# A change to a kernel

A Trainium2 kernel in raw Bass. Each change is traced through the code before it is run; then its result is given, and at the end why.

## The inputs

From the reference program:

~~~python
D_MODEL = 1024
BATCH = 1
SEQ = 256
DEPTH = 1
DEC_BATCH = 8
DEC_SEQ = 8
PAST_LEN = 2048
PAGE_SIZE = 128
N_MEM = 256
D_A = D_MODEL // 2
CONV_A = 3
D_B = D_MODEL // 2
CONV_B = 31
N_XHEADS = 4
XHEAD_DIM = D_MODEL // 8
D_X = N_XHEADS * XHEAD_DIM
N_BRANCH = 3
D_IN = 3 * D_A + 2 * D_B + D_X + N_BRANCH * D_MODEL
N_EXPERTS = 32
TOP_K = 4
D_FF = D_MODEL
SWIGLU_LIMIT = 7.0
SWIGLU_ALPHA = 1.702
MOE_BLOCK = 128
EPS = 1e-5
kernel_name = 'hybrid_gatedconv_conformer_memxattn_moe_step'
_drawn_inputs = setup_inputs
def setup_inputs(seed: int = 0) -> dict:
    key = jax.random.key(seed)
    ks = jax.random.split(key, 40)
    D = D_MODEL
    L = DEPTH
    def nrm(k, shape, scale):
        return scale * jax.random.normal(k, shape, jnp.float32)
    return {
        'x_prompt': nrm(ks[0], (BATCH, SEQ, D), 1.0),
        'x_sample': nrm(ks[1], (DEC_BATCH, DEC_SEQ, D), 1.0),
        'mem_prompt': nrm(ks[2], (BATCH, N_MEM, D), 1.0),
        'state_conv_a': nrm(ks[3], (L, DEC_BATCH, CONV_A - 1, D_A), 1.0),
        'state_conv_b': nrm(ks[4], (L, DEC_BATCH, CONV_B - 1, D_B), 0.5),
        'cache_mem_k': nrm(ks[5], (L, DEC_BATCH, N_MEM, N_XHEADS, XHEAD_DIM), 1.0),
        'cache_mem_v': nrm(ks[6], (L, DEC_BATCH, N_MEM, N_XHEADS, XHEAD_DIM), 1.0),
        'norm_mix': 1.0 + nrm(ks[7], (L, D), 0.02),
        'w_in': nrm(ks[8], (L, D, D_IN), D ** -0.5),
        'w_conv_a': nrm(ks[9], (L, CONV_A, D_A), CONV_A ** -0.5),
        'w_out_a': nrm(ks[10], (L, D_A, D), D_A ** -0.5),
        'w_conv_b': nrm(ks[11], (L, CONV_B, D_B), CONV_B ** -0.5),
        'b_conv_b': nrm(ks[12], (L, D_B), 0.02),
        'ln_conv_b_g': 1.0 + nrm(ks[13], (L, D_B), 0.02),
        'ln_conv_b_b': nrm(ks[14], (L, D_B), 0.02),
        'w_out_b': nrm(ks[15], (L, D_B, D), D_B ** -0.5),
        'norm_mem': 1.0 + nrm(ks[16], (L, D), 0.02),
        'w_mem_kv': nrm(ks[17], (L, D, 2 * D_X), D ** -0.5),
        'w_out_x': nrm(ks[18], (L, D_X, D), D_X ** -0.5),
        'w_o': nrm(ks[19], (L, D, D), D ** -0.5),
        'norm_ffn': 1.0 + nrm(ks[20], (L, D), 0.02),
        'w_router': nrm(ks[21], (L, D, N_EXPERTS), D ** -0.5),
        'b_router': nrm(ks[22], (L, N_EXPERTS), 0.01),
        'w_gu': nrm(ks[23], (L, N_EXPERTS, D, 2 * D_FF), D ** -0.5),
        'b_gu': nrm(ks[24], (L, N_EXPERTS, 2 * D_FF), 0.01),
        'w_dn': nrm(ks[25], (L, N_EXPERTS, D_FF, D), D_FF ** -0.5),
        'b_dn': nrm(ks[26], (L, N_EXPERTS, D), 0.01),
        'norm_final': 1.0 + nrm(ks[27], (D,), 0.02),
    }
def setup_inputs(seed=0):
    import zlib
    import numpy as np
    out = dict(_drawn_inputs(seed))
    spreads = {}
    factors = {'ln_conv_b_b': 2.735,
     'norm_mem': 2.854,
     'b_router': 3.011,
     'b_gu': 8.0,
     'b_dn': 8.0,
     'norm_final': 9.64,
     'ln_conv_b_g': 2.717}
    for name, (base, spread) in spreads.items():
        noise = np.random.default_rng([zlib.crc32(name.encode()), seed]).standard_normal(out[name].shape)
        drawn = base * np.exp(spread * noise) if base else spread * noise
        out[name] = __import__('jax').numpy.asarray(drawn.astype(out[name].dtype))
    for name, factor in factors.items():
        out[name] = (out[name] * factor).astype(out[name].dtype)
    return out
~~~

## The kernel

This version passes the check below. Parts that the changes do not touch are left out, as marked.

~~~python
import concourse.bass as bass
from concourse import mybir
from contextlib import ExitStack
F32 = mybir.dt.float32
I32 = mybir.dt.int32
U32 = mybir.dt.uint32
ALU = mybir.AluOpType
ACT = mybir.ActivationFunctionType
AX = mybir.AxisListType
P = 128
D = 1024
KT = D // P
SEQ = 256
NS, LS = 8, 8
T = SEQ + NS * LS
TT = 3
ROWS = [P, P, T - 2 * P]
CH = 512
CT = CH // P
CA, CB = 3, 31
HEADS, HD = 4, 128
MEM = 256
# ... lines 23 to 25 left out
SLOTS = 6
# ... lines 27 to 30 left out
PADA, PADB = CA - 1, CB - 1
EXTA = PADA + SEQ + NS * (PADA + LS)
EXTB = PADB + SEQ + NS * (PADB + LS)
CHUNKS = ["val", "gate", "c", "h", "k", "v", "q", "b",
# ... lines 35 to 47 left out
def slot_of(n):
    return n % SLOTS
# ... lines 50 to 78 left out
def program(nc, a, o, ctx):
    def sb(name, shape, dt=F32):
        return ctx.enter_context(nc.sbuf_tensor(name, shape, dt))
    def sem(name):
        return ctx.enter_context(nc.semaphore(name))
    ring = sb("ring", [P, SLOTS, 4096])
    XX = sb("XX", [P, 2 * TT, D])
    X, XN = XX[:, 0:TT, :], XX[:, TT:2 * TT, :]
    arena = sb("arena", [P, 19872])
    PS = ctx.enter_context(nc.psum_tensor("PS", [P, 8, 512], F32))
    def view(at, *dims):
        n = 1
        for d in dims:
            n *= d
        v = arena[:, at:at + n]
        names = "abcdef"[:len(dims)]
        if len(dims) > 1:
            v = v.rearrange(f"p ({' '.join(names)}) -> p {' '.join(names)}",
                            **{names[i]: dims[i] for i in range(1, len(dims))})
        return v
    hT = view(0, KT, T)
    extB = view(2560, CT, EXTB)
    convB = view(4920, CT, T)
    extA = view(6200, CT, EXTA)
    convA = view(7552, CT, T)
    QW = T + 24
    qT = view(8832, HEADS, QW)
    stA = view(8832, CH)
    rowsW = view(8832 + 512, CH)
    merged = view(10208, KT, T)
    memx = view(10208, 2, D)
    sq = view(10208, CT, T)
    rs = view(10208 + CT * T, T)
    memT = view(12768, KT, MEM)
    probs = view(12768, KT, MEM)
    kvn = view(14816, 2, 2, 512)
    kT = view(16864, HEADS, MEM)
# ... lines 116 to 132 stand in the diff
    top = view(9312, TT, 8)
    idxf = view(9336, TT, 8)
    idxu = view(9360, TT, 8).bitcast(U32)
    M = view(9384, TT, NE)
# ... lines 137 to 160 left out
    spare = [view(10208, 2 * D), view(12768, 2 * D)]
    entries = view(16352, TT, TOPK, 2, NE)
    junk2 = view(8192, D)
    GT = XN[:, 1, 0:T]
    bdn = XN[:, 1, 512:D]
# ... lines 166 to 169 left out
    XG = [view(15328, D), view(18400, D)]
# ... lines 171 to 173 left out
    nffnB = view(18400, D)
    hotw = [sb("hotw", [P, TT, P])[:], view(14816, TT, P)]
    W = [sb("W", [P, 2, T])[:], XN[:, 0, 0:2 * T].rearrange("p (b t) -> p b t", b=2)]
    final = X
# ... lines 178 to 180 left out
    before = sb("before", [P, P])
# ... lines 182 to 186 left out
    CW = sb("CW", [P, CT, CA + CB + 3])
# ... lines 188 to 198 left out
    def zA(ct=slice(None)):
        return extA[:, ct, PADA + SEQ:EXTA].rearrange("p c (s l) -> p c s l", s=NS) if isinstance(ct, slice) \
            else extA[:, ct, PADA + SEQ:EXTA].rearrange("p (s l) -> p s l", s=NS)
    def zB(ct=slice(None)):
        return extB[:, ct, PADB + SEQ:EXTB].rearrange("p c (s l) -> p c s l", s=NS) if isinstance(ct, slice) \
# ... lines 204 to 211 stand in the diff
    x_normed, mem_normed = sem("x_normed"), sem("mem_normed")
    xt_done, xt_read, mt_done, mt_read = sem("xt_done"), sem("xt_read"), sem("mt_done"), sem("mt_read")
    xt_read_high, first_moved = sem("xt_read_high"), sem("first_moved")
    st_in_done, st_in_read = sem("st_in_done"), sem("st_in_read")
    z_done, z_read, pool_mul = sem("z_done"), sem("z_read"), sem("pool_mul")
    kv_done, kv_read, kt_done, kt_read = sem("kv_done"), sem("kv_read"), sem("kt_done"), sem("kt_read")
    so_packed, so_done, so_read = sem("so_packed"), sem("so_done"), sem("so_read")
    dve_chain, act_chain = sem("dve_chain"), sem("act_chain")
    convb_done, conva_done = sem("convb_done"), sem("conva_done")
    conv_summed, sq_summed = sem("conv_summed"), sem("sq_summed")
    mean_done, centred, squared, var_done, ln_std, ln_scaled, branchB = (
        sem(s) for s in ("mean_done", "centred", "squared", "var_done", "ln_std", "ln_scaled", "branchB"))
# ... lines 224 to 230 stand in the diff
        sem(s) for s in ("ffn_sq", "ffn_normed", "ht_done", "ht_read", "logits_done"))
    top_ready, exp4, masks_ready, pos_done, cnt_done, cnt_ready, hot_ready = (
        sem(s) for s in ("top_ready", "exp4", "masks_ready", "pos_done", "cnt_done", "cnt_ready", "hot_ready"))
    first_done, wr_ready = sem("first_done"), sem("wr_ready")
    nffn_in, bias_in, h_out = (sem(s) for s in ("nffn_in", "bias_in", "h_out"))
    gates_ready, summed = (sem(s) for s in ("gates_ready", "summed"))
    bdn_in, dense_ready, gt_done, gt_ready, bd_done, bd_added = (
        sem(s) for s in ("bdn_in", "dense_ready", "gt_done", "gt_ready", "bd_done", "bd_added"))
    yr_in = [sem(f"yr_in{i}") for i in range(TOPK)]
    fin_in, fin_out = sem("fin_in"), sem("fin_out")
    zeroed, hot_made, w_turned, w_copied = sem("zeroed"), sem("hot_made"), sem("w_turned"), sem("w_copied")
# ... lines 242 to 244 left out
    main = {s: sem(s) for s in names}
    bonus_in = sem("bonus_in")
    first_half = sem("first_half")
    h_rows = nc.dram_tensor("h_rows", (T, D), F32, kind="Internal").ap()
    y_rows = nc.dram_tensor("y_rows", (TOPK * T, D), F32, kind="Internal").ap()
    y_half = y_rows.rearrange("r (h c) -> (r h) c", h=2)
    b_gu = a["b_gu"][0].rearrange("e (g h n) -> e g h n", g=2, h=2)
    w_in = a["w_in"][0].rearrange("(p k) n -> p k n", p=P)
    w_kv = a["w_mem_kv"][0].rearrange("(p k) n -> p k n", p=P)
# ... lines 254 to 261 stand in the diff
        return ring[:, slot_of(n), :].rearrange("p (k n) -> p k n", k=k)
    def room(s):
        return ring[:, s, :] if s < SLOTS else ring_low[:, s - SLOTS, :]
# ... lines 265 to 272 stand in the diff
        if tt < 2:
            return PS[:, 6 + half, :].rearrange("p (k t) -> p k t", k=4)
        return PS[:, 2 + half, 0:256].rearrange("p (k t) -> p k t", k=4)
    def moe_loaded(m):
        s = moe_slot(m)
        return loaded[s] if s < SLOTS else low_in[s - SLOTS]
# ... lines 279 to 283 left out
    def _(sp):
        sp.dma_start(X[:, 0, :], x_p[:, 0, :]).then_inc(x_rows[0], 16)
        sp.dma_start(X[:, 1, :], x_p[:, 1, :]).then_inc(x_rows[1], 16)
        sp.dma_start(X[0:ROWS[2], 2, :], x_s).then_inc(x_rows[2], 16)
        def mixer_chunk(n):
            name = CHUNKS[n]
            if n >= SLOTS:
                sp.wait_ge(*used_up[CHUNKS[n - SLOTS]])
            if n == 0:
# ... lines 293 to 295 left out
                sp.dma_start(slot(n, KT)[:, :, 256:512], half).then_inc(loaded[slot_of(n)], 16)
            elif name in ZCOL:
                sp.dma_start(slot(n, KT), w_in[:, :, ZCOL[name]:ZCOL[name] + 512]).then_inc(loaded[slot_of(n)], 16)
            elif name in ("k", "v"):
                c = 512 * (name == "v")
                sp.dma_start(slot(n, KT), w_kv[:, :, c:c + 512]).then_inc(loaded[slot_of(n)], 16)
            elif name[0] == "o":
                w = a["w_out_" + name[1].lower()][0].rearrange("(t p) n -> p t n", p=P)
# ... lines 304 to 312 stand in the diff
        used_up = {name: (z_done, 4 * (i + 1)) for i, name in enumerate(("val", "gate", "c", "h", "q", "b"))}
        used_up |= {"k": (kv_done, 2), "v": (kv_done, 4), "s0": (o_done, HEADS + 2), "s1": (o_done, HEADS + 4),
                    "s2": (o_done, HEADS + 6), "s3": (o_done, HEADS + 8), "wo0": (wo_done, 3), "wo1": (wo_done, 3)}
        for i, b in enumerate("ABX"):
            used_up |= {f"g{b}0": (y_done, 8 * i + 4), f"g{b}1": (y_done, 8 * i + 8), f"o{b}": (y_done, 8 * i + 8)}
        for n in range(NMIX):
            mixer_chunk(n)
            if CHUNKS[n] == "gate":
                sp.dma_start(memx[:], a["mem_prompt"][0].rearrange("(t p) d -> p t d", p=P)).then_inc(mem_in, 16)
            if CHUNKS[n] == "gB0":
# ... lines 323 to 325 left out
                    .then_inc(zeroed, 16)
            if CHUNKS[n] == "gA0":
                sp.wait_ge(kv_read, 4)
# ... lines 329 to 345 stand in the diff
                return sp.dma_start(moe_ring(m, 2), wgu[e, :, 2 * c:2 * c + 2, :])
            return sp.dma_start(moe_ring(m, 4), wdn[e, c - 4])
        def free(v, m):
# ... lines 349 to 352 left out
        for i in range(RING):
            m = RINGED[i]
            if moe_slot(m) < SLOTS:
                sp.wait_ge(*used_up[CHUNKS[NMIX - SLOTS + (i if i < 4 else i - 2)]])
# ... lines 357 to 368 left out
        def over_stream(w):
# ... lines 370 to 373 left out
            for i, m in enumerate(RINGED):
# ... lines 375 to 387 left out
        y_p = o["y_prompt"][0].rearrange("(t p) d -> p t d", p=P)
        for tt in range(2):
            sp.wait_ge(fin_out, tt + 1)
# ... lines 391 to 397 stand in the diff
        nc.gpsimd.memset(before[:], 1.0)
        nc.gpsimd.memset(eps[:], EPS)
        nc.gpsimd.memset(onesC[:], 1.0 / CH)
# ... lines 401 to 420 left out
        nc.gpsimd.memset(extA[:, :, 0:PADA], 0.0)
        nc.gpsimd.memset(extB[:, :, 0:PADB], 0.0).then_inc(consts, 1)
        def product(j, dst_p, dst_s, k):
            pool.wait_ge(z_read, j + 1)
            t = tmp[:, j % 2, :]
            nc.gpsimd.tensor_tensor(dst_p, dst_p, t[:, 0:SEQ], ALU.mult)
            nc.gpsimd.tensor_tensor(dst_s, dst_s, t[:, SEQ:T].rearrange("p (s l) -> p s l", s=NS), ALU.mult) \
                .then_inc(pool_mul, 1)
        for ct in range(CT):
            product(4 + ct, extB[:, ct, PADB:PADB + SEQ], zB(ct)[:, :, PADB:], ct)
        for ct in range(CT):
# ... lines 432 to 439 stand in the diff
        def gather(v, e):
            if NE * v + e > 1:
                pool.wait_ge(main["xt_turned"], NE * v + e - 1)
# ... lines 443 to 470 left out
        pool.wait_ge(small_in, 16 * 9)
# ... lines 472 to 497 left out
    def _(act):
        act.dma_start(nmix[:], a["norm_mix"][0].rearrange("(p k) -> p k", p=P)).then_inc(nmix_in, 16)
        act.dma_start(nmem[:], a["norm_mem"][0].rearrange("(p k) -> p k", p=P)).then_inc(small_in, 16)
        act.dma_start(rowsW[0:CB, :], a["w_conv_b"][0]).then_inc(small_in, 16)
        act.dma_start(rowsW[WA:WA + CA, :], a["w_conv_a"][0]).then_inc(small_in, 16)
        act.dma_start(rowsW[BB:BB + 1, :], a["b_conv_b"]).then_inc(small_in, 16)
        act.dma_start(rowsW[LG:LG + 1, :], a["ln_conv_b_g"]).then_inc(small_in, 16)
        act.dma_start(rowsW[LB:LB + 1, :], a["ln_conv_b_b"]).then_inc(small_in, 16)
# ... lines 506 to 512 left out
        for tt in range(TT):
# ... lines 514 to 516 left out
            nc.scalar.activation(ss[0:r, tt:tt + 1], ss[0:r, tt:tt + 1], ACT.Sqrt, bias=eps[0:r, :],
                                 scale=1.0 / D).then_inc(ffn_sq, 1)
        for tt in range(TT):
            r = ROWS[tt]
            act.wait_ge(xt_done, 2 * tt + 2)
            if tt == 0:
                act.wait_ge(nmix_in, 16)
            for k in range(4, 8):
                last = nc.scalar.activation(hT[:, k, tt * P:tt * P + r], PS[:, 2 * tt + 1, (k - 4) * r:(k - 3) * r], ACT.Copy,
                                            scale=nmix[:, k:k + 1])
            last.then_inc(xt_read_high, 1)
        act.dma_start(wr[:], a["w_router"][0].rearrange("(p k) e -> p k e", p=P)).then_inc(small_in, 16)
        act.dma_start(nffn[:], a["norm_ffn"][0].rearrange("(p k) -> p k", p=P)).then_inc(small_in, 16)
        act.dma_start(br[:], a["b_router"].partition_broadcast(P)).then_inc(small_in, 16)
        act.dma_start(stA[0:NS * PADA, :], a["state_conv_a"][0].rearrange("s r c -> (s r) c")).then_inc(state_in, 16)
        for i in range(2):
            act.dma_start(stB[0:4 * PADB, i, :],
                          a["state_conv_b"][0, 4 * i:4 * i + 4].rearrange("s r c -> (s r) c")).then_inc(state_in, 16)
        def mem_norm():
            act.wait_ge(mem_in, 16)
            for mt in range(2):
                link(nc.scalar.activation(junk[:], memx[:, mt, :], ACT.Square, accum_out=ss[:, 3 + mt:4 + mt]))
            nc.scalar.activation(ss[:, 3:5], ss[:, 3:5], ACT.Sqrt, bias=eps[:], scale=1.0 / D).then_inc(ffn_sq, 1)
        def mem_turned(ks):
            act.wait_ge(small_in, 16 * 9)
            for k in ks:
                act.wait_ge(mt_done, k + 1)
                nc.scalar.activation(memT[:, k, :], PS[:, 4 + k % 4, 0:MEM], ACT.Copy, scale=nmem[:, k:k + 1]) \
# ... lines 545 to 551 left out
        def split(dst_p, dst_s, z):
            nc.scalar.activation(dst_p, z[:, 0:SEQ], ACT.Copy)
            return nc.scalar.activation(dst_s, z[:, SEQ:T].rearrange("p (s l) -> p s l", s=NS), ACT.Copy)
# ... lines 555 to 559 left out
        for ct in range(CT):
            j, z = z_tile()
            split(extB[:, ct, PADB:PADB + SEQ], zB(ct)[:, :, PADB:], z).then_inc(z_read, 1)
            if ct == 1:
                mem_norm()
        for ct in range(CT):
# ... lines 566 to 568 left out
        for ct in range(CT):
            j, z = z_tile()
            split(extA[:, ct, PADA:PADA + SEQ], zA(ct)[:, :, PADA:], z).then_inc(z_read, 1)
        for ct in range(CT):
            to_tmp(ACT.Copy, (pool_mul, 4 + ct - 1))
        for i in range(4):
            act.wait_ge(kv_done, i + 1)
            nc.scalar.activation(kvn[:, i % 2, i // 2, :], PS[:, 4 + i, :], ACT.Copy).then_inc(kv_read, 1)
        for i in range(2):
# ... lines 578 to 587 stand in the diff
            nc.scalar.activation(qT[:, h, 0:T], z, ACT.Copy).then_inc(z_read, 1)
        def b_tile(ct):
            to_tmp(ACT.Copy, (pool_mul, 8 + max(ct - 1, 0)))
        def exps(i, units, psum, dst):
            for u in range(units):
                last = nc.scalar.activation(dst[:, u, :], psum[:, u * MEM:(u + 1) * MEM], ACT.Exp,
# ... lines 594 to 598 left out
        def prompt_pt(h):
# ... lines 600 to 602 left out
            nc.scalar.activation(pT[:, h % 2].rearrange("p m t -> p (m t)"), PS[:, 4 + h, :], ACT.Copy) \
# ... lines 604 to 625 left out
        for ct in range(CT):
            nc.scalar.activation(convB[:, ct, :], convB[:, ct, :], ACT.Silu, bias=CW[:, ct, LB:LB + 1],
                                 scale=CW[:, ct, LG:LG + 1]).then_inc(branchB, 1)
        def gate_tile(g):
# ... lines 630 to 640 stand in the diff
            act.wait_ge(pt_done, i - 1)
            exps(i, 1, PS[:, 6, :], probs[:, s % 2:s % 2 + 1, :])
        def sample_pt(s):
            i = HEADS + s
            act.wait_ge(pt_done, i + 1)
            act.wait_ge(o_done, i - 1)
            nc.scalar.activation(pT[:, s % 2].rearrange("p m t -> p (m t)")[:, 0:MEM], PS[:, 7, 0:MEM], ACT.Copy) \
                .then_inc(pt_read, 1)
        for g in range(16):
# ... lines 650 to 656 stand in the diff
                sample_exp(s)
        gate_tile(16)
        sample_pt(NS - 1)
# ... lines 660 to 669 left out
        def norm(tt):
            r = ROWS[tt]
            act.wait_ge(x2_ready, tt + 1)
            link(nc.scalar.activation(junk2[0:r, :], X[0:r, tt, :], ACT.Square, accum_out=ss[0:r, tt:tt + 1]))
            nc.scalar.activation(ss[0:r, tt:tt + 1], ss[0:r, tt:tt + 1], ACT.Sqrt, bias=eps[0:r, :],
                                 scale=1.0 / D).then_inc(ffn_sq, 1)
        def turned(tt):
            r = ROWS[tt]
            for half in range(2) if tt == 2 else (1,):
                act.wait_ge(ht_done, 2 * tt + half + 1)
                nc.scalar.activation(h2T[:, tt % 2, 4 * half:4 * half + 4, 0:r], turn_half(tt, half), ACT.Copy) \
# ... lines 681 to 693 left out
        def move_tokens(v, e):
            act.wait_ge(main["xt_turned"], NE * v + e + 1)
            if e == 1:
                nc.scalar.activation(xT[:, 0:4, :].rearrange("p k t -> p (k t)"), PS[:, 6, :], ACT.Copy) \
                    .then_inc(main["xT_half"], 1)
                nc.scalar.activation(xT[:, 4:8, :].rearrange("p k t -> p (k t)"), PS[:, 7, :], ACT.Copy) \
                    .then_inc(main["xT_ready"], 1)
                return
            nc.scalar.activation(xT[:].rearrange("p k t -> p (k t)"), PS[:, 6:8, :].rearrange("p a b -> p (a b)"),
                                 ACT.Copy).then_inc(main["xT_ready"], 1)
        def move_out(v, e, direct=False):
            act.wait_ge(main["dn_done"], NE * v + e + 1)
            if direct:
                nc.scalar.activation(ubuf[:], PS[:, 4:6, :], ACT.Copy).then_inc(main["zs_ready"], 1)
# ... lines 708 to 710 left out
            nc.scalar.activation(Zs[:], PS[:, 4:6, :], ACT.Copy).then_inc(main["zs_ready"], 1)
        def move_weights(x, n):
            act.wait_ge(w_turned, n)
            nc.scalar.activation(W[x], PS[:, 6:8, 0:T], ACT.Copy).then_inc(w_copied, 1)
        def window(v, lo=0, hi=NE, direct=False):
            if v:
                move_tokens(v, 0)
            for e in range(lo, hi):
                if e == 0:
                    move_tokens(v, 1)
                if e == NE - 1 and v == 0:
# ... lines 722 to 725 left out
                    nc.scalar.activation(GT[0:2 * NE, :], PS[0:2 * NE, 7, 0:T], ACT.Copy).then_inc(gt_ready, 1)
# ... lines 727 to 738 left out
        nc.scalar.activation(xT[:, 0:4, :].rearrange("p k t -> p (k t)"), PS[:, 0, :], ACT.Copy).then_inc(first_moved, 1)
# ... lines 740 to 770 left out
        for tt in range(TT):
# ... lines 772 to 775 left out
            nc.scalar.activation(ss[0:r, tt:tt + 1], ss[0:r, tt:tt + 1], ACT.Sqrt, bias=eps[0:r, :],
                                 scale=1.0 / D).then_inc(ffn_sq, 1)
    @block.vector
    def _(dve):
# ... lines 780 to 794 left out
        def x_turned(tt):
            r = ROWS[tt]
            dve.wait_ge(xt_done, 2 * tt + 1)
            if tt == 0:
                dve.wait_ge(nmix_in, 16)
# ... lines 800 to 827 left out
        def conv(width, ext, zs, out, w0, pad, ct, bias_col, done):
            prev = None
            out_s = out[:, ct, SEQ:T].rearrange("p (s l) -> p s l", s=NS)
            for t in range(width):
                wt = CW[:, ct, w0 + t:w0 + t + 1]
                for dst, src in ((out[:, ct, 0:SEQ], ext[:, ct, t:t + SEQ]), (out_s, zs[:, :, t:t + LS])):
# ... lines 834 to 840 left out
                    else:
                        ins = nc.vector.scalar_tensor_tensor(dst, src, wt, dst, ALU.mult, ALU.add)
# ... lines 843 to 845 left out
        def conv_a(ct):
            dve.wait_ge(pool_mul, 4 + ct + 1)
            conv(CA, extA, zA(ct), convA, WA, PADA, ct, None, conva_done)
        for ct in range(CT):
            dve.wait_ge(pool_mul, ct + 1)
            conv(CB, extB, zB(ct), convB, WB, PADB, ct, CW[:, ct, BB:BB + 1], convb_done)
# ... lines 852 to 859 left out
        for ct in range(CT):
# ... lines 861 to 865 left out
        for ct in range(1, CT):
            link(nc.vector.tensor_tensor(sq[:, 0, :], sq[:, 0, :], sq[:, ct, :], ALU.add))
        dve.sem_inc(sq_summed, 1)
        SC = float(HD) ** -0.5
        def maxima(i, units, psum):
            dve.wait_ge(sc_done, i + 1)
            link(nc.vector.tensor_reduce(mx[:, i, 0:units], psum, AX.X, ALU.max))
            nc.vector.tensor_scalar(mx[:, i, 0:units], mx[:, i, 0:units], -SC, None, ALU.mult).then_inc(mx_ready, 1)
        def normalise(i, units, dst):
            dve.wait_ge(exp_done, i + 1)
            link(nc.vector.reciprocal(sm[:, i, 0:units], sm[:, i, 0:units]))
            for u in range(units):
                last = nc.vector.tensor_scalar(dst[:, u, :], dst[:, u, :], sm[:, i, u:u + 1], None, ALU.mult)
            last.then_inc(p_ready, 1)
        for h in range(HEADS):
# ... lines 881 to 883 left out
        normalise(HEADS - 1, 2, probs[:, 2 * HEADS - 2:2 * HEADS, :])
        dve.wait_ge(ln_std, 1)
        link(nc.vector.reciprocal(rs[:], rs[:]))
        for ct in range(CT):
            last = nc.vector.tensor_tensor(convB[:, ct, :], convB[:, ct, :], rs[:], ALU.mult)
        last.then_inc(ln_scaled, 1)
        for h in range(HEADS):
            dve.wait_ge(o_done, h + 1)
            nc.vector.tensor_copy(oT[:, h, 0:SEQ], PS[:, 4 + h, 0:SEQ]).then_inc(o_read, 1)
        def gate_tile(g):
# ... lines 894 to 899 left out
            else:
                if g > 8:
                    dve.wait_ge(merged_ready, g - 8)
# ... lines 903 to 908 stand in the diff
                dve.wait_ge(o_turned, s)
            nc.vector.tensor_copy(oRows, PS[:, 7, MEM:MEM + HD]).then_inc(o_rows_read, 1)
        def sample_out(s):
            dve.wait_ge(o_turned, s + 1)
            nc.vector.tensor_copy(oT[:, :, SEQ + LS * s:SEQ + LS * (s + 1)],
                                  PS[:, 6, MEM:MEM + P].rearrange("p (h l) -> p h l", h=HEADS)[:, :, 0:LS]) \
                .then_inc(o_read, 1)
        for g in range(16):
            gate_tile(g)
            s = g // 2
            if g % 2 == 1:
                maxima(HEADS + s, 1, PS[:, 6, 0:MEM].rearrange("p (u m) -> p u m", u=1))
# ... lines 921 to 934 stand in the diff
            if tt < 2:
                x = X[:, tt, :].rearrange("p (a b) -> p a b", a=2)
                nc.vector.tensor_tensor(x, PS[:, 2 * tt:2 * tt + 2, :], x, ALU.add).then_inc(x2_ready, 1)
            else:
                for h in range(2):
                    x = X[0:r, tt, h * 512:(h + 1) * 512]
# ... lines 941 to 946 left out
        def norm(tt, k0, k1):
            r = ROWS[tt]
            nc.vector.scalar_tensor_tensor(
                XN[0:r, tt, :].rearrange("p (k q) -> p k q", k=KT)[:, k0:k1, :],
                X[0:r, tt, :].rearrange("p (q k) -> p k q", k=KT)[:, k0:k1, :], rstd[0:r, tt:tt + 1],
# ... lines 952 to 957 left out
        def choose(tt):
# ... lines 959 to 967 left out
            link(nc.vector.tensor_reduce(M[0:r, tt, :], hits[0:r].rearrange("p j e -> p e j"), AX.X, ALU.add))
# ... lines 969 to 978 left out
        def counts():
# ... lines 980 to 982 left out
            link(nc.vector.tensor_reduce(maxf[:, 0:1], cntf[:], AX.X, ALU.max))
# ... lines 984 to 1142 left out
    def _(pe):
        mm = nc.tensor.matmul
        def tr(out, in_):
            n = in_.shape[0]
            return nc.tensor.transpose(out, in_, ident[0:n, 0:n])
# ... lines 1148 to 1165 left out
        def turn_states():
            pe.wait_ge(small_in, 16 * 9)
            pe.wait_ge(state_in, 16 * 3)
# ... lines 1169 to 1177 left out
            for i in range(2):
                for ct in range(CT):
                    n = 4 * PADB
                    last = tr(PS[:, 5 + i, ct * n:(ct + 1) * n], stB[0:n, i, ct * P:(ct + 1) * P])
                last.then_inc(st_in_done, 1)
        def arrive(n):
            pe.wait_ge(loaded[slot_of(n)], arrived(n))
        def chunk(name):
            return CHUNKS.index(name)
# ... lines 1187 to 1199 left out
        def z_chunk(name):
            n = chunk(name)
            if n:
                arrive(n)
            else:
                pe.wait_ge(first_half, 16)
            for m in range(4):
                if n == 0 and m == 2:
                    arrive(n)
# ... lines 1209 to 1212 left out
        n = chunk("gate")
        arrive(n)
# ... lines 1215 to 1223 left out
        for i, name in enumerate(("k", "v")):
            n = chunk(name)
            arrive(n)
# ... lines 1227 to 1233 left out
        for h in range(HEADS):
            for mt in range(2):
                c = (h % 2) * MEM + mt * P
                last = tr(PS[:, 4 + h // 2, c:c + P], kvn[:, mt, 0, h * P:(h + 1) * P])
            if h % 2:
                last.then_inc(kt_done, 1)
# ... lines 1240 to 1254 stand in the diff
        def ln_var():
            pe.wait_ge(sq_summed, 1)
            mm(PS[:, 3, 0:T], onesC[:], sq[:, 0, :], start=True, stop=True).then_inc(var_done, 1)
# ... lines 1258 to 1264 stand in the diff
                          start=True, stop=True)
            last.then_inc(sc_done, 1)
        def prompt_pt(h):
            pe.wait_ge(p_ready, h + 1)
            for mt in range(2):
                for tt in range(2):
                    last = tr(PS[:, 4 + h, mt * MEM + tt * P:mt * MEM + (tt + 1) * P],
                              probs[:, 2 * h + tt, mt * P:(mt + 1) * P])
            last.then_inc(pt_done, 1)
        def prompt_o(h):
            pe.wait_ge(pt_read, h + 1)
            for mt in range(2):
                last = mm(PS[:, 4 + h, 0:SEQ], kvn[:, mt, 1, h * P:(h + 1) * P], pT[:, h % 2, mt, :],
                          start=mt == 0, stop=mt == 1)
            last.then_inc(o_done, 1)
        def q_tile(h):
            z_tile(chunk("q"), h)
        def b_tile(ct):
            z_tile(chunk("b"), ct)
        arrive(chunk("q"))
# ... lines 1285 to 1291 left out
        arrive(chunk("b"))
# ... lines 1293 to 1300 left out
        b_tile(2)
        prompt_pt(2)
        prompt_o(1)
# ... lines 1304 to 1325 stand in the diff
                pe.wait_ge(o_read, HEADS + s - 1)
            c = SEQ + LS * s
            for h in range(HEADS):
                last = mm(PS[32 * h:32 * h + 32, 6, 0:MEM], qT[:, h, c:c + 32], kTs[:, h, :], start=True, stop=True)
            last.then_inc(sc_done, 1)
        def sample_pt(s):
            pe.wait_ge(p_ready, HEADS + s + 1)
            if s:
                pe.wait_ge(o_rows_read, s)
            for m in range(2):
                last = tr(PS[:, 7, m * P:(m + 1) * P], probs[:, s % 2, m * P:(m + 1) * P])
# ... lines 1337 to 1342 stand in the diff
            for m in range(2):
                for h in range(HEADS):
                    last = mm(PS[32 * h:32 * h + 32, 7, MEM:MEM + HD], pts[:, m * P + 32 * h:m * P + 32 * h + 32],
                              values[:, m, h * HD:(h + 1) * HD], start=m == 0, stop=m == 1)
            last.then_inc(o_done, 1)
        def sample_turn(s):
            pe.wait_ge(o_rows_read, s + 1)
            if s:
                pe.wait_ge(o_read, HEADS + s)
            tr(PS[:, 6, MEM:MEM + P], oRows).then_inc(o_turned, 1)
        ACTS = (convA, convB, oT)
        def gate_z(g):
            n = chunk(f"g{'ABX'[g // 8]}{g % 8 // 4}")
            arrive(n)
            z_tile(n, g % 4)
        def gate_y(g):
            b, m = g // 8, g % 8
            no = chunk(f"o{'ABX'[b]}")
            arrive(no)
# ... lines 1362 to 1366 left out
            if g == 8:
                pe.wait_ge(branchB, CT)
            if g == 16:
                pe.wait_ge(o_read, HEADS + NS)
# ... lines 1371 to 1376 left out
        for g in range(16):
            gate_z(g)
            if g == 0:
                prompt_o(HEADS - 1)
# ... lines 1381 to 1387 stand in the diff
                    sample_turn(s - 2)
            else:
                sample_scores(s)
# ... lines 1391 to 1393 left out
        sample_pt(NS - 1)
        sample_turn(NS - 2)
        gate_z(17)
        sample_o(NS - 1)
        gate_z(18)
        sample_turn(NS - 1)
# ... lines 1400 to 1405 left out
        for c in range(2):
            arrive(chunk(f"wo{c}"))
        def out_proj(tt, ks):
            r = ROWS[tt]
            for k in ks:
                if tt == 0:
                    pe.wait_ge(merged_ready, 8 + k + 1)
                w = slot(chunk(f"wo{k // 4}"), 4)
                for half in range(2):
                    dst = PS[:, 2 * tt + half, :] if tt < 2 else PS[64 * half:64 * half + r, 4, :]
                    last = mm(dst, merged[:, k, tt * P:tt * P + r], w[:, k % 4, half * 512:(half + 1) * 512],
                              start=k == 0, stop=k == KT - 1)
            return last
        def turn_rows(tt):
# ... lines 1420 to 1423 left out
            for k in range(KT):
                last = tr(turn_half(tt, k // 4)[:, k % 4, :], X[0:r, tt, k:D:KT])
# ... lines 1426 to 1712 left out
def kernel(**inputs):
# ... lines 1714 to 1718 left out
    arrays, ins, outs = {}, {}, {}
    for name in _INS:
        x = _np.ascontiguousarray(inputs[name])
        arrays[f"in_{name}"] = x
        ins[name] = nc.dram_tensor(f"in_{name}", x.shape, _mybir.dt.from_np(x.dtype), kind="ExternalInput").ap()
    for name, shape in _OUTS:
        outs[name] = nc.dram_tensor(f"out_{name}", shape, _mybir.dt.float32, kind="ExternalOutput").ap()
# ... lines 1726 to 1728 left out
~~~

## The check

Each version is built for the chip and then run in the instruction-level simulator with its race detector on. The run must end, and the outputs must be finite and agree with the reference within bounds. A version can fail by a data race, a semaphore race, a deadlock, NaN or inf, wrong values, a read of memory that it has not written, or a refusal by the build. The simulator fills memory that was never written with NaN and refuses most reads of bytes that still belong to an earlier tile. The race detector takes semaphore waits and drains, with what follows from them, as order. Queue order serves between TensorE's matmuls and transposes, except in the row-tile case below; on another engine it does not order a compute instruction's write after an earlier compute instruction's read, whatever the distance. It also counts as data races, when nothing orders them, two engines on one PSUM bank and 32-partition quadrant, reads included; two matmuls from different row tiles of one tiling mode into one bank and quadrant; and two Pool instructions in which different Q7 cores both read or both write the same 16 partitions, the cores being counted from each operand's start partition. A wait on an engine's compute instruction covers its earlier compute instructions. Most reads of SBUF or PSUM bytes last written under another tensor's name are refused, padding included.

## Change 1, to the kernel above

~~~diff
--- before.py
+++ after.py
@@ -116,17 +116,16 @@
     junk = view(16864, D)
     pT = view(17888, 2, 2, MEM)
     stB = view(17888, 2, CH)
-    newB = view(17888, CT, NS * PADB)
-    newA = view(17888 + CT * NS * PADB, CT, NS * PADA)
+    NEWB, NEWP, NEWA, NEWQ = 0, NS * LS, NS * LS + PADB, NS * LS + PADB + NS * PADA
+    NEW = NEWQ + PADA
+    newS = view(17888, CT, NEW)
     tmp = view(18912, 2, T)
     tmp2 = view(19552, T)
     xnf = XN[:, :, :].rearrange("p a b -> p (a b)")
     oT = xnf[:, 0:HEADS * T].rearrange("p (h t) -> p h t", h=HEADS)
     kTs = xnf[:, HEADS * T:HEADS * T + D].rearrange("p (h m) -> p h m", h=HEADS)
     oRows = xnf[:, HEADS * T + D:HEADS * T + D + HD]
-    xf = X[:, :, :].rearrange("p a b -> p (a b)")
-    outB = xf[:, 0:1024].rearrange("p (a c) -> p a c", a=2)
-    outBp, outA, outAp = (xf[:, 1024 + 512 * i:1536 + 512 * i] for i in range(3))
+    outS = xnf[:, HEADS * T + D + HD:HEADS * T + D + HD + CH]
     ring_low = view(0, 2, 4096)
     xT = view(8192, KT, WIN)
     L = view(9216, TT, NE)
@@ -204,8 +203,8 @@
             else extB[:, ct, PADB + SEQ:EXTB].rearrange("p (s l) -> p s l", s=NS)
     loaded = [sem(f"loaded{i}") for i in range(SLOTS)]
     x_rows = [sem(f"x_rows{tt}") for tt in range(TT)]
-    nmix_in, mem_in, small_in, state_in, x_again = (
-        sem(s) for s in ("nmix_in", "mem_in", "small_in", "state_in", "x_again"))
+    nmix_in, mem_in, small_in, state_in = (
+        sem(s) for s in ("nmix_in", "mem_in", "small_in", "state_in"))
     low_in = [sem(f"low_in{i}") for i in range(RING - SLOTS)]
     keys_in = [sem(f"keys_in{i}") for i in range(4)]
     outs, consts = sem("outs"), sem("consts")
@@ -224,7 +223,7 @@
     sc_done, mx_ready, exp_done, p_ready = sem("sc_done"), sem("mx_ready"), sem("exp_done"), sem("p_ready")
     pt_done, pt_read, o_done, o_read = sem("pt_done"), sem("pt_read"), sem("o_done"), sem("o_read")
     o_rows_read, o_turned = sem("o_rows_read"), sem("o_turned")
-    kts_done, kts_read = sem("kts_done"), sem("kts_read")
+    keys_turned = sem("keys_turned")
     y_done, gated, merged_ready, wo_done, x2_ready = (
         sem(s) for s in ("y_done", "gated", "merged_ready", "wo_done", "x2_ready"))
     ffn_sq, ffn_normed, ht_done, ht_read, logits_done = (
@@ -254,8 +253,8 @@
     w_o = a["w_o"][0].rearrange("(t p) n -> p t n", p=P)
     wgu = a["w_gu"][0].rearrange("e (p k) n -> e p k n", p=P)
     wdn = a["w_dn"][0].rearrange("e (h p j) n -> e h p j n", h=2, p=P)
-    ck = a["cache_mem_k"][0].rearrange("s (p m) h d -> p s (m h d)", p=P)
-    cv = a["cache_mem_v"][0].rearrange("s (p m) h d -> p s (m h d)", p=P)
+    ck = a["cache_mem_k"][0].rearrange("s (b m) h (i d) -> i m s h b d", m=32, i=4)
+    cv = a["cache_mem_v"][0].rearrange("s (m p) h d -> p s m (h d)", p=P)
     x_p = a["x_prompt"][0].rearrange("(t p) d -> p t d", p=P)
     x_s = a["x_sample"].rearrange("s l d -> (s l) d")
     def slot(n, k):
@@ -265,8 +264,8 @@
     def moe_ring(m, k):
         return room(moe_slot(m)).rearrange("p (k n) -> p k n", k=k)
     def samples(n):
-        v = ring[:, slot_of(n), :].rearrange("p (f s m c) -> p f s m c", f=2, s=2, m=2)
-        return v[:, 0], v[:, 1]
+        v = ring[:, slot_of(n), :].rearrange("p (f s c) -> p f s c", f=2, s=2)
+        return v[:, 0], v[:, 1].rearrange("p s (m c) -> p s m c", m=2)
     def in_block(v, b):
         return v[:, b:WIN:2]
     def turn_half(tt, half):
@@ -304,9 +303,12 @@
                 sp.dma_start(slot(n, 4), w).then_inc(loaded[slot_of(n)], 16)
             elif name[0] == "s":
                 s = 2 * int(name[1])
-                flat = ring[:, slot_of(n), :].rearrange("p (f s c) -> p f s c", f=2, s=2)
-                sp.dma_start(flat[:, 0], ck[:, s:s + 2, :]).then_inc(keys_in[s // 2], 16)
-                sp.dma_start(flat[:, 1], cv[:, s:s + 2, :]).then_inc(loaded[slot_of(n)], 16)
+                keys, values = samples(n)
+                for j in range(2):
+                    for i in range(4):
+                        sp.dma_start(keys[32 * i:32 * i + 32, j].rearrange("p (h b d) -> p h b d", h=HEADS, d=32),
+                                     ck[i, :, s + j]).then_inc(keys_in[s // 2], 16)
+                sp.dma_start(values, cv[:, s:s + 2]).then_inc(loaded[slot_of(n)], 16)
             else:
                 t = 4 * int(name[2])
                 sp.dma_start(slot(n, 4), w_o[:, t:t + 4, :]).then_inc(loaded[slot_of(n)], 16)
@@ -329,17 +331,15 @@
                 for i, name in enumerate(("new_k", "new_v")):
                     sp.dma_start(o[name][0, 0].rearrange("(t p) h d -> p t (h d)", p=P), kvn[:, :, i, :]) \
                         .then_inc(outs, 16)
-                sp.wait_ge(so_read, 5)
-                for i in range(2):
-                    sp.dma_start(o["new_b_sample"][0, 4 * i:4 * i + 4].rearrange("s r c -> (s r) c"),
-                                 outB[0:4 * PADB, i, :]).then_inc(outs, 16)
-                sp.dma_start(o["new_b_prompt"][0, 0], outBp[0:PADB, :]).then_inc(outs, 16)
-                sp.dma_start(o["new_a_sample"][0].rearrange("s r c -> (s r) c"), outA[0:NS * PADA, :]) \
-                    .then_inc(outs, 16)
-                sp.dma_start(o["new_a_prompt"][0, 0], outAp[0:PADA, :]).then_inc(outs, 16)
-                sp.wait_ge(outs, 16 * 7)
-                sp.dma_start(X[:, 0:2, :], x_p).then_inc(x_again, 16)
-                sp.dma_start(X[0:ROWS[2], 2, :], x_s).then_inc(x_again, 16)
+                kept = PADB - LS
+                sp.dma_start(o["new_b_sample"][0, :, 0:kept, :], a["state_conv_b"][0, :, LS:PADB, :]).then_inc(outs, 16)
+                sp.wait_ge(so_read, 1)
+                for s in range(NS):
+                    sp.dma_start(o["new_b_sample"][0, s, kept:PADB, :], outS[NEWB + LS * s:NEWB + LS * (s + 1), :]) \
+                        .then_inc(outs, 16)
+                sp.dma_start(o["new_b_prompt"][0, 0], outS[NEWP:NEWA, :]).then_inc(outs, 16)
+                sp.dma_start(o["new_a_sample"][0].rearrange("s r c -> (s r) c"), outS[NEWA:NEWQ, :]).then_inc(outs, 16)
+                sp.dma_start(o["new_a_prompt"][0, 0], outS[NEWQ:NEW, :]).then_inc(outs, 16)
         def expert_chunk(m):
             e, c = STREAM[m]
             if c < 4:
@@ -391,7 +391,7 @@
             sp.dma_start(y_p[:, tt, :], final[:, tt, :]).then_inc(outs, 16)
         sp.wait_ge(fin_out, 3)
         sp.dma_start(o["y_sample"].rearrange("s l d -> (s l) d"), final[0:ROWS[2], 2, :]).then_inc(outs, 16)
-        sp.wait_ge(outs, 16 * 10)
+        sp.wait_ge(outs, 16 * (9 + NS))
     @block.gpsimd
     def _(pool):
         nc.gpsimd.memset(ident[:], 0.0)
@@ -432,8 +432,10 @@
             product(12 + ct, extA[:, ct, PADA:PADA + SEQ], zA(ct)[:, :, PADA:], 4 + ct)
         pool.wait_ge(st_in_read, 4)
         pool.wait_ge(pool_mul, 8)
-        nc.gpsimd.tensor_copy(newB[:].rearrange("p c (s r) -> p c s r", s=NS), zB()[:, :, :, LS:])
-        nc.gpsimd.tensor_copy(newA[:].rearrange("p c (s r) -> p c s r", s=NS), zA()[:, :, :, LS:]).then_inc(so_packed, 1)
+        nc.gpsimd.tensor_copy(newS[:, :, NEWB:NEWP].rearrange("p c (s r) -> p c s r", s=NS), zB()[:, :, :, PADB:])
+        nc.gpsimd.tensor_copy(newS[:, :, NEWP:NEWA], extB[:, :, SEQ:SEQ + PADB])
+        nc.gpsimd.tensor_copy(newS[:, :, NEWA:NEWQ].rearrange("p c (s r) -> p c s r", s=NS), zA()[:, :, :, LS:])
+        nc.gpsimd.tensor_copy(newS[:, :, NEWQ:NEW], extA[:, :, SEQ:SEQ + PADA]).then_inc(so_packed, 1)
         for ct in range(CT):
             pool.wait_ge(conva_done, ct + 1)
             product(20 + ct, convA[:, ct, 0:SEQ], convA[:, ct, SEQ:T].rearrange("p (s l) -> p s l", s=NS), 8 + ct)
@@ -578,10 +580,8 @@
             act.wait_ge(kt_done, i + 1)
             nc.scalar.activation(kT[:, 2 * i:2 * i + 2, :].rearrange("p h m -> p (h m)"), PS[:, 4 + i, :], ACT.Copy) \
                 .then_inc(kt_read, 1)
-        for i, (dst, n) in enumerate(((outB[:, 0], 4 * PADB), (outB[:, 1], 4 * PADB), (outBp, PADB),
-                                      (outA, NS * PADA), (outAp, PADA))):
-            act.wait_ge(so_done, i + 1)
-            nc.scalar.activation(dst[0:n, :], PS[0:n, 6 + i % 2, :], ACT.Copy).then_inc(so_read, 1)
+        act.wait_ge(so_done, 1)
+        nc.scalar.activation(outS[0:NEW, :], PS[0:NEW, 6, :], ACT.Copy).then_inc(so_read, 1)
         SC = float(HD) ** -0.5
         def q_tile(h):
             j, z = z_tile()
@@ -630,11 +630,6 @@
             if g == 0:
                 act.wait_ge(pool_mul, 12)
             to_tmp(ACT.Sigmoid, (gated, g - 1) if g >= 2 else None)
-        def keys_t(s):
-            act.wait_ge(kts_done, s + 1)
-            act.wait_ge(sc_done, HEADS + s)
-            nc.scalar.activation(kTs[:].rearrange("p h m -> p (h m)"), PS[:, 4:6, :].rearrange("p a b -> p (a b)"),
-                                 ACT.Copy).then_inc(kts_read, 1)
         def sample_exp(s):
             i = HEADS + s
             act.wait_ge(mx_ready, i + 1)
@@ -650,7 +645,6 @@
             gate_tile(g)
             s = g // 2
             if g % 2 == 0:
-                keys_t(s)
                 if s >= 1:
                     sample_pt(s - 1)
             else:
@@ -903,6 +897,11 @@
                 nc.vector.tensor_tensor(tmp2[:], PS[:, 2 + g % 2, 0:T], tmp[:, g % 2, :], ALU.mult).then_inc(gated, 1)
                 dve.wait_ge(gated, g + 1)
                 nc.vector.tensor_tensor(merged[:, m, :], merged[:, m, :], tmp2[:], ALU.add).then_inc(merged_ready, 1)
+        def turn_keys(s):
+            dve.wait_ge(keys_in[s // 2], 16 * 8)
+            dve.wait_ge(sc_done, HEADS + s)
+            nc.vector.transpose(kTs[:].rearrange("p h m -> p (h m)"), samples(CHUNKS.index(f"s{s // 2}"))[0][:, s % 2, :]) \
+                .then_inc(keys_turned, 1)
         def sample_rows(s):
             dve.wait_ge(o_done, HEADS + s + 1)
             if s:
@@ -921,14 +920,15 @@
                 normalise(HEADS + s, 1, probs[:, s % 2:s % 2 + 1, :])
                 if s >= 1:
                     sample_rows(s - 1)
-            elif s >= 2:
-                sample_out(s - 2)
+            else:
+                turn_keys(s)
+                if s >= 2:
+                    sample_out(s - 2)
         sample_out(NS - 2)
         sample_rows(NS - 1)
         sample_out(NS - 1)
         for g in range(16, 24):
             gate_tile(g)
-        dve.wait_ge(x_again, 32)
         def add_x(tt):
             r = ROWS[tt]
             dve.wait_ge(wo_done, tt + 1)
@@ -1240,15 +1240,9 @@
         pe.wait_ge(pool_mul, 8)
         pe.wait_ge(kv_read, 4)
         pe.wait_ge(so_packed, 1)
-        sources = [lambda ct: newB[:, ct, 0:4 * PADB], lambda ct: newB[:, ct, 4 * PADB:],
-                   lambda ct: extB[:, ct, SEQ:SEQ + PADB], lambda ct: newA[:, ct, :],
-                   lambda ct: extA[:, ct, SEQ:SEQ + PADA]]
-        for i, (src, n) in enumerate(zip(sources, (4 * PADB, 4 * PADB, PADB, NS * PADA, PADA))):
-            if i >= 2:
-                pe.wait_ge(so_read, i - 1)
-            for ct in range(CT):
-                last = tr(PS[0:n, 6 + i % 2, ct * P:(ct + 1) * P], src(ct))
-            last.then_inc(so_done, 1)
+        for ct in range(CT):
+            last = tr(PS[0:NEW, 6, ct * P:(ct + 1) * P], newS[:, ct, :])
+        last.then_inc(so_done, 1)
         def ln_mean():
             pe.wait_ge(conv_summed, 1)
             mm(PS[:, 2, 0:T], onesC[:], rs[:], start=True, stop=True).then_inc(mean_done, 1)
@@ -1258,7 +1252,7 @@
         def prompt_scores(h):
             if h == 0:
                 pe.wait_ge(kt_read, 2)
-                pe.wait_ge(so_read, 5)
+                pe.wait_ge(so_read, 1)
             pe.wait_ge(z_read, 16 + h + 1)
             for tt in range(2):
                 last = mm(PS[:, 4 + h, tt * MEM:(tt + 1) * MEM], qT[:, h, tt * P:(tt + 1) * P], kT[:, h, :],
@@ -1304,22 +1298,10 @@
         b_tile(3)
         prompt_pt(3)
         prompt_o(2)
-        def sample_keys(s):
-            n = chunk(f"s{s // 2}")
-            arrive(n)
-            pe.wait_ge(keys_in[s // 2], 16)
+        def sample_scores(s):
+            pe.wait_ge(keys_turned, s + 1)
             if s == 0:
                 pe.wait_ge(o_read, HEADS)
-            else:
-                pe.wait_ge(kts_read, s)
-            keys = samples(n)[0][:, s % 2]
-            for h in range(HEADS):
-                for m in range(2):
-                    c = (h % 2) * MEM + m * P
-                    last = tr(PS[:, 4 + h // 2, c:c + P], keys[:, m, h * P:(h + 1) * P])
-            last.then_inc(kts_done, 1)
-        def sample_scores(s):
-            pe.wait_ge(kts_read, s + 1)
             if s:
                 pe.wait_ge(exp_done, HEADS + s)
             if s >= 2:
@@ -1337,6 +1319,7 @@
             last.then_inc(pt_done, 1)
         def sample_o(s):
             n = chunk(f"s{s // 2}")
+            arrive(n)
             pe.wait_ge(pt_read, HEADS + s + 1)
             values = samples(n)[1][:, s % 2]
             pts = pT[:, s % 2].rearrange("p m t -> p (m t)")
@@ -1381,7 +1364,6 @@
             gate_y(g)
             s = g // 2
             if g % 2 == 0:
-                sample_keys(s)
                 if s >= 1:
                     sample_pt(s - 1)
                 if s >= 2:
~~~

### Trace

1. Hunks in order.
 - Arena views: `newB`/`newA` become `newS` at 17888, [4, 112]. `outS` takes `xnf` columns 2432..2943, and the output rows held in `X` go.
 - Semaphores: `x_again`, `kts_done` and `kts_read` go; `keys_turned` comes.
 - `ck`, `cv` and `samples`: a new layout of cached keys and values.
 - SP: eight key DMAs and one value DMA per s-chunk; the state outputs are rewritten, and the `outs` wait and the reload of X go.
 - SP tail: the final count becomes `16 * (9 + NS)`.
 - Pool: four copies into `newS`.
 - ScalarE: one copy of bank 6 into `outS`; `keys_t` goes.
 - VectorE: `turn_keys` is added; the wait on `x_again` goes.
 - TensorE: four transposes into bank 6; `sample_keys` goes; `sample_scores` waits on `keys_turned`; `sample_o` calls `arrive`.

2. Packed state. NEWB=0, NEWP=64, NEWA=94, NEWQ=110, NEW=112. `newS` is 448 words, 17888..18335, inside the 1024 words the old pair held, and `pool.wait_ge(st_in_read, 4)` still precedes it. `zB()[:, :, :, PADB:]` gives the 8 new columns per sample. The old output was ext columns 8..37; the first 22, columns 8..29, are old state rows 8..29, which the DRAM-to-DRAM copy of `LS:PADB` supplies to rows 0..21. Columns 30..37 go to rows 22..29 by `outS[8s : 8s+8]`. Prompt rows and the A rows use the same source slices as before. The values are right. `pool.wait_ge(pool_mul, 8)` covers the products.

3. Transposes. Each `tr(PS[0:112, 6, ...], newS[:, ct, :])` takes [128,112] and gives [112,128]; four fill 512 columns, one bank. `so_done` reaches 1 and ScalarE waits for 1; `so_read` reaches 1, which SP and `prompt_scores(0)` wait for. Bank 6 is next written by `prompt_scores(2)`, after that wait. This closes.

4. Keys. `samples` gives keys [P, 2, 1024]. A DMA (j, i) puts memory row 32b+m, head h, feature 32i+d at partition 32i+m, column 256h+32b+d. Does a blockwise transpose suffice? The Trainium skill's Vector engine page says the transpose works on independent 32x32 blocks. Block (i, h, b) turned gives partition 32i+d, column 256h+32b+m, which is `kTs[feature, h, memory]` in natural order. Both operands lie in SBUF, start at partition 0 and are F32. Values use `(m p)`: memory 128m+p at partition p, matching `probs[:, s % 2, m * P:(m + 1) * P]` turned. This closes with correct values.

5. Key counts. Two j times four i is eight DMAs, 128 on `keys_in[s // 2]`, and `turn_keys` waits for `16 * 8`, the full count. Values arrive on `loaded`, waited by the new `arrive(n)` in `sample_o`. Reuse of the slot of s0 waits for `o_done` HEADS+2; that follows sample 1's probabilities, its scores, hence `keys_turned` 2. No key read is left open.

6. Loop order. s=0: VectorE runs `gate_tile(0)`, then waits `sc_done` 4 (prompt scores, already issued), turns, and TensorE takes it at g=1. s=3: VectorE at g=6 waits `sc_done` 7, produced by `sample_scores(2)` at g=5. s=7: it waits 11, produced at g=13. `sample_out(s - 2)` now follows `turn_keys(s)`; TensorE at that g needs only p_ready from the preceding odd g for `sample_pt(s - 1)`. Could the key DMA wait for later TensorE work? TensorE used to block on the same chunk after `gate_y(2s)`, before `sample_pt(s - 1)`, so no later work was needed. No cycle appears. Banks 4 and 5 are no longer used by the sample loop, and `o_read` HEADS is waited in `sample_scores(0)` before bank 6 is written.

7. X. It is no longer overwritten by output rows in the printed lines, so `add_x` can use the rows first loaded through `x_rows`. The removal of `x_again` is sound for X's values.

8. Final count. `outs` increments: 2 for new_k and new_v, 1 for kept rows, 8 sample rows, 3 others, 3 for y: 17. The final wait is 9+8=17. This agrees.

9. Lifetime of `outS`, start. HEADS*T=1280, plus 1024, plus 128 is 2432; the end is 2944. `XN` rows are 1024 wide, so this is `XN[:, 2, 384:896]`. Its earlier normed x was turned by TensorE before `so_done`, so ScalarE's write is ordered. `oT` ends at 1280, `kTs` at 2304 and `oRows` at 2432: disjoint.

10. Lifetime of `outS`, end. Which later write touches it? The VectorE `norm(tt, k0, k1)` writes `XN[0:r, tt, :]`; with tt=2 and r=64 it covers partitions 0..63, columns 2048..3071 of `xnf`. The DMAs reading `outS[NEWB + LS * s:NEWB + LS * (s + 1), :]` read partitions 0..63, columns 2432..2943, exactly overlapping. What orders the write after those reads? The old path for outputs was `sp.wait_ge(outs, 16 * 7)`, then the X reload, then `dve.wait_ge(x_again, 32)`. All three are gone. The new SP block issues 12 DMAs and goes on to the next chunk without any wait on `outs`.

11. Could another wait cover it? Later chunk loads on SP increment `loaded`, and VectorE's norm follows these through TensorE. The Trainium skill's DMA page says completion is not FIFO per issuing engine, so a later load's semaphore proves nothing about an earlier output DMA. `so_read` shows only that ScalarE wrote `outS`. The next printed wait on `outs` is the last one in SP, after `fin_out`, far after the FFN norm. Some norm lines are left out, but they are unchanged: an `outs` threshold that the old code could meet before the y stores is at most 16*7, while 14 output DMAs now precede, so such a wait could not prove all of them done.

12. A second case of the same loss. The new_k/new_v DMAs read `kvn`, arena 14816..16863. They too were covered by `outs` 16*7 and `x_again`. Later `hotw[1]` at 14816, `XG[0]` at 15328 and `entries` at 16352 lie over it. Their writers are mostly left out, but the printed ordering is lost for them as well.

13. Weighing. Values, counts, layouts and the handshake of the keys hold. The fault is the unordered pair in step 10: SP DMA reads of `outS` against the VectorE norm writing `XN[0:64, 2, :]`. Being a missing order, it exists on every schedule, and a detector that takes only waits and drains as order should report it even if the DMA would in practice finish long before. Step 12 is of the same kind. The forecast is a data race; the remaining doubt is how the detector treats DMAs of one queue.

Verdict before the run: it fails with a data race (chance of passing: 17 in 100).

### Result

The version passed the check.

## Why change 1 passed

A near version failed with a semaphore race:

~~~text
SemaphoreRace: DVE (I-4440) waits for semaphore $115 keys_in0 >= 64, which can be met by SP (I-88) (incremented it to 16), SP (I-89) (incremented it to 32), SP (I-90) (incremented it to 48), SP (I-91) (incremented it to 64) and also by SP (I-92) (incremented it to 80), SP (I-93) (incremented it to 96), SP (I-94) (incremented it to 112), SP (I-95) (incremented it to 128): on hardware the wait may pass after either.
~~~

From that version to this one:

~~~diff
--- before.py
+++ after.py
@@ -899,5 +899,5 @@
                 nc.vector.tensor_tensor(merged[:, m, :], merged[:, m, :], tmp2[:], ALU.add).then_inc(merged_ready, 1)
         def turn_keys(s):
-            dve.wait_ge(keys_in[s // 2], 16 * 4 * (s % 2 + 1))
+            dve.wait_ge(keys_in[s // 2], 16 * 8)
             dve.wait_ge(sc_done, HEADS + s)
             nc.vector.transpose(kTs[:].rearrange("p h m -> p (h m)"), samples(CHUNKS.index(f"s{s // 2}"))[0][:, s % 2, :]) \
~~~

The easiest place to break is the shared key semaphore. For each pair of samples SP issues eight key DMAs, four for each `j`, all incrementing `keys_in[s // 2]` by 16. The near version waited for `16 * 4 * (s % 2 + 1)`, so sample 0 waited for 64. The message says that this can be met by SP I-88 to I-91 and also by I-92 to I-95, the other sample's DMAs. The DMA page gives the chip's reason: DMAs in flight on one semaphore can fill each other's count. The passing line, `dve.wait_ge(keys_in[s // 2], 16 * 8)`, asks for all 128, which only all eight can supply. The key turn then precedes the scores through `keys_turned`, and `dve.wait_ge(sc_done, HEADS + s)` protects `kTs` from overwriting.

The other exposed place is `outS`, read by SP's DMAs and later overwritten by the norm of row tile 2. Likely the order comes from later loads: the DMA page says that a later descriptor's completion on one queue of one SDMA engine guarantees that earlier ones have finished reading. The `wo` loads span 128 partitions, so all 16 engines, and `arrive(chunk(f"wo{c}"))` precedes `wo_done`, `add_x` and the norm. That the detector uses this rule is inferred from the pass.

The trace in hindsight. Step 11 went wrong. It used the sentence that completion is not FIFO per issuing engine to conclude that a later load "proves nothing about an earlier output DMA". That holds for a later DMA on fewer engines. The hazard in step 10 is an overwrite after a DMA's read, and the same page says that, within one queue of one SDMA engine, a later descriptor's completion guarantees that earlier reads have finished. The printed chain should have been followed: SP issues the output DMAs and later the `wo` loads over 128 partitions; TensorE executes `arrive(chunk(f"wo{c}"))`; VectorE waits `dve.wait_ge(wo_done, tt + 1)` before `x2_ready` and the norm. Step 12 repeats the error for `kvn`; step 13 calls it a missing order on every schedule. The removed `outs` and `x_again` waits guarded `X` being reloaded over its output rows, a need that ended with those rows. Step 5 reached the right count of 128, but did not ask whether a smaller threshold could be met by the other sample's DMAs. Step 6 says that TensorE needs only `p_ready` at an even g; `sample_pt` and `sample_turn` also wait for `o_rows_read`, and `sample_turn` for `o_read`, but VectorE supplies those at earlier g, so the conclusion of no cycle stands.

To carry over. When a change drops a wait on a DMA that reads SBUF, check whether a later, waited DMA on the same queue covers all its engines before calling the overwrite unordered. When several DMAs share one semaphore, a waiter's count should take in every DMA whose increment is ordered neither after the wait nor after the increments that the wait counts.
